# A change to a kernel

A Trainium2 kernel in Tile. Each change is traced through the code before it is run; then its result is given, and at the end why.

## The inputs

From the reference program:

~~~python
D_MODEL = 1024
BATCH = 1
SEQ = 2048
DEPTH = 1
D_INNER = D_MODEL
HEAD_DIM = 64
N_HEADS = D_INNER // HEAD_DIM
N_MIXERS = 2
GRID_W = 64
NA_ROWS = 8
NA_COLS = 16
NA_QBLOCK = 16
NA_KBLOCK = NA_QBLOCK + NA_COLS
DIL_PAIRS = ((128, 1), (512, 4), (2048, 16))
N_DIL_GROUPS = len(DIL_PAIRS)
RMS_EPS = 1e-6
NEG_INF = -1e30
kernel_name = "hybrid_natten_dilated_encoder"
_drawn_inputs = setup_inputs
def setup_inputs(seed: int = 0) -> dict:
    key = jax.random.key(seed)
    ks = jax.random.split(key, 10)
    f32 = jnp.float32
    n_in_a = 4 * D_INNER
    n_in_b = (3 * N_DIL_GROUPS + 1) * D_INNER
    return {
        "x": jax.random.normal(ks[0], (BATCH, SEQ, D_MODEL), f32),
        "norm_0": 1.0 + 0.02 * jax.random.normal(ks[1], (D_MODEL,), f32),
        "w_in_0": jax.random.normal(ks[2], (D_MODEL, n_in_a), f32) * D_MODEL ** -0.5,
        "rpb_0": 0.02 * jax.random.normal(ks[3], (N_HEADS, 2 * NA_ROWS - 1, 2 * NA_COLS - 1), f32),
        "w_out_0": jax.random.normal(ks[4], (D_INNER, D_MODEL), f32) * D_INNER ** -0.5,
        "norm_1": 1.0 + 0.02 * jax.random.normal(ks[5], (D_MODEL,), f32),
        "w_in_1": jax.random.normal(ks[6], (D_MODEL, n_in_b), f32) * D_MODEL ** -0.5,
        "w_out_1": jax.random.normal(ks[7], (D_INNER, D_MODEL), f32) * D_INNER ** -0.5,
        "norm_f": 1.0 + 0.02 * jax.random.normal(ks[8], (D_MODEL,), f32),
    }
def setup_inputs(seed=0):
    import zlib
    import numpy as np
    out = dict(_drawn_inputs(seed))
    spreads = {}
    factors = {'norm_0': 8.0, 'rpb_0': 24.106, 'norm_f': 8.985}
    for name, (base, spread) in spreads.items():
        noise = np.random.default_rng([zlib.crc32(name.encode()), seed]).standard_normal(out[name].shape)
        drawn = base * np.exp(spread * noise) if base else spread * noise
        out[name] = __import__('jax').numpy.asarray(drawn.astype(out[name].dtype))
    for name, factor in factors.items():
        out[name] = (out[name] * factor).astype(out[name].dtype)
    return out
~~~

## The kernel

This version passes the check below. Parts that the changes do not touch are left out, as marked.

~~~python
from contextlib import ExitStack
import numpy as np
import concourse.bass as bass
import concourse.tile as tile
from concourse import mybir
from concourse._compat import with_exitstack
from concourse.masks import make_identity
F32 = mybir.dt.float32
F32R = mybir.dt.float32r
BF16 = mybir.dt.bfloat16
I32 = mybir.dt.int32
AF = mybir.ActivationFunctionType
OP = mybir.AluOpType
PSUM = bass.MemoryType.PSUM
DRAM = bass.MemoryType.DRAM
S, D, H, HD = 2048, 1024, 16, 64
ROWS, GW, KH, KW = 32, 64, 8, 16
NK = D // 128
NU = 4 * D // 256
NP = H // 2
EPS = 1e-6
ROOT = (0.703952253, 2.38924456)
ROOT_K = 2 * (2 * ROOT[0]) ** 2
NF_SCALE = -2 * ROOT[0] * 0.375 * ROOT_K ** 2
NEG = -1e30
RES_BUFS, RES_EARLY = 3, 1
KEY_ROWS = [(0, 11), (4, 19), (12, 27), (20, 32)]
ROW_TYPE = [0, 1, 1, 2]
COL_TYPE = [0, 1, 1, 2]
TYPE_N = [(KEY_ROWS[t][1] - KEY_ROWS[t][0]) * 24 for t in (0, 1, 3)]
TAB_AT = [6 * sum(TYPE_N[:t]) for t in range(4)]
EDGE = 8
KINDS = {"q": 0, "k": 4, "v": 8, "g": 12}
def bias_tables(rpb):
    out = []
    for t in range(3):
        T = (0, 1, 3)[t]
        r0, r1 = KEY_ROWS[T]
        for C in (0, 1, 3):
            half, qr, col, strip, kr, kc = np.ogrid[:2, T * 8:T * 8 + 8, :8, :3, r0:r1, :8]
            qc = C * 16 + half * 8 + col
            kc = C * 16 + half * 8 + (strip - 1) * 8 + kc
            rs = np.clip(qr - KH // 2, 0, ROWS - KH)
            cs = np.clip(qc - KW // 2, 0, GW - KW)
            ok = (kr >= rs) & (kr < rs + KH) & (kc >= cs) & (kc < cs + KW)
            dr = np.clip(kr - qr + KH - 1, 0, 2 * KH - 2)
            dc = np.clip(kc - qc + KW - 1, 0, 2 * KW - 2)
            tab = np.where(ok[None], rpb[:, dr, dc], np.float32(NEG)).reshape(NP, 2, 128, -1)
            out += [tab[:, 0], tab[:, 1]]
    return np.concatenate(out, axis=2)
@with_exitstack
def build(ctx, tc, x, xr, xt, wg, tab, w_out, n0, nf, out):
    nc = tc.nc
    ctx.enter_context(tc.manual_schedule())
    dram = ctx.enter_context(tc.tile_pool(name="dram", bufs=1, space=DRAM))
    qd = [dram.tile([128, S], F32, name=f"qd{p}") for p in range(NP)]
    kd = [dram.tile([128, S], F32, name=f"kd{p}") for p in range(NP)]
    sgd = [dram.tile([128, S], F32, name=f"sgd{p}") for p in range(NP)]
    vd = [dram.tile([4, S, 128], F32, name=f"vd{u}") for u in range(2)]
    ogd = [dram.tile([128, 4, NP, 128], F32, name=f"ogd{T}") for T in range(4)]
    def pool(name, bufs):
        p = ctx.enter_context(tc.tile_pool(name=name, bufs=bufs))
        return lambda shape, dt, nm: p.tile(shape, dt, name=nm, tag=name)
    one = ctx.enter_context(tc.tile_pool(name="one", bufs=1))
# ... lines 65 to 71 left out
    def vh(shape, dt, nm):
        if not vhalf:
            t = vp([128, 1024], dt, nm)
            vhalf.extend((t[:, :512], t[:, 512:]))
        return vhalf.pop(0)
# ... lines 77 to 79 left out
    pt = pool("pt", 1)
    emp = pool("emp", 2)
    ep = pool("ep", 2)
    def sixths():
        t = pt([128, 3072], F32R, "sixths")
        return [t[:, i * 512:i * 512 + 512] for i in range(6)]
# ... lines 86 to 88 left out
    tiny = ctx.enter_context(tc.tile_pool(name="tiny", bufs=6))
    banks = ctx.enter_context(tc.tile_pool(name="banks", bufs=8, space=PSUM))
    def bank(n, name):
        return banks.tile([128, n], F32, name=name, tag="bank")
# ... lines 93 to 95 left out
    for _ in range(8):
        nc.tensor.matmul(zp, z[:, :128], z, start=True, stop=True)
    ident = one.tile([128, 128], F32, name="ident")
    make_identity(nc, ident)
    ones = one.tile([128, 128], F32, name="ones")
    nc.vector.memset(ones, 1.0)
    onesr = one.tile([128, 128], F32R, name="onesr")
    rt = one.tile([128, 16], F32, name="rt")
    rth = one.tile([128, 8], F32, name="rth")
    g0 = one.tile([128, NK], F32, name="g0")
    accs = [one.tile([128, 512], F32, name=f"acc{i}") for i in range(2)]
    nc.scalar.dma_start(g0, n0)
    def rsqrt(y, m, n):
        h = tiny.tile([128, 8], I32, name="h")[:, :n]
        a = tiny.tile([128, 8], F32, name="a")[:, :n]
        nc.vector.tensor_scalar(h, m.bitcast(I32), 1, None, op0=OP.arith_shift_right)
        nc.vector.tensor_scalar(y.bitcast(I32), h, -1, 0x5F3759DF, op0=OP.mult, op1=OP.add)
        for _ in range(3):
            nc.vector.tensor_tensor(a, y, y, OP.mult)
            nc.vector.scalar_tensor_tensor(a, a, -0.5, m, op0=OP.mult, op1=OP.mult)
            nc.vector.scalar_tensor_tensor(y, a, 1.5, y, op0=OP.add, op1=OP.mult)
    hh, hl = {}, {}
    rb = {}
    raws, wh, wl, asked_at = {}, {}, {}, {}
    woh, wol = {}, {}
    def load_item(it):
        kind, a, b = it
        t = raws[it] = raw([128, 512], F32, "raw")
        asked_at[it] = now()
        if kind == "w":
            nc.sync.dma_start(t, wg[a[0], :, 512 * b:512 * b + 512])
        else:
            nc.sync.dma_start(t, w_out[a * 128:(a + 1) * 128, b * 512:(b + 1) * 512])
    def use_item(it):
        kind, a, b = it
# ... lines 131 to 138 left out
        else:
            h, l = xs([128, 512], F32R, "woh"), xs([128, 512], F32R, "wol")
            woh[a, b], wol[a, b] = h, l
            nc.scalar.activation(h, t, AF.Copy)
            nc.vector.tensor_tensor(l, t, h.bitcast(F32), OP.subtract)
    rows = {}
    def square(t, half, tile_):
        c = t // 4
        if c not in rows:
            rows[c] = tiny.tile([128, 8], F32, name="ss")
        i = 2 * (t % 4) + half
        nc.scalar.activation(tile_, tile_, AF.Square, accum_out=rows[c][:, i:i + 1])
    def stats(c):
        ss = rows.pop(c)
        m = tiny.tile([128, 8], F32, name="m")[:, :4]
        nc.vector.tensor_tensor(m, ss[:, 0:8:2], ss[:, 1:8:2], OP.add)
        nc.vector.tensor_scalar(m, m, 1.0 / D, EPS, op0=OP.mult, op1=OP.add)
        rsqrt(rt[:, 4 * c:4 * c + 4], m, 4)
        if c < 2:
            nc.vector.tensor_scalar(rth[:, 4 * c:4 * c + 4], rt[:, 4 * c:4 * c + 4], 0.5, None, op0=OP.mult)
    dgs = {}
    def diagonal(c):
        dg = ev([128, 512], F32, "dg")
        for i in range(4):
            nc.vector.tensor_scalar(dg[:, i * 128:(i + 1) * 128], ident, rt[:, 4 * c + i:4 * c + i + 1], None,
                                    op0=OP.mult)
        dgs[c] = h, l = ev([128, 512], F32R, "dgh"), ev([128, 512], F32R, "dgl")
        nc.scalar.activation(h, dg, AF.Copy)
        nc.vector.tensor_tensor(l, dg, h.bitcast(F32), OP.subtract)
    def spread_rstd(c):
        p = bank(512, "prb")
        h, l = dgs.pop(c)
        nc.tensor.matmul(p, onesr, h, start=True, stop=False)
        nc.tensor.matmul(p, onesr, l, start=False, stop=True)
        rb[c] = rbp([128, 512], F32, "rb")
        if c < 2:
            nc.scalar.activation(lay("k", rb[c]), of("k", p), AF.Copy)
        else:
            nc.scalar.activation(rb[c], p, AF.Copy)
    def reorder_rstd(c):
        t = rbp([128, 512], F32, "rb")
        nc.scalar.activation(t.rearrange("p (s r c) -> p s r c", r=8, c=8),
                             rb[c].rearrange("p (r s c) -> p s r c", s=8, c=8), AF.Copy)
        rb[c] = t
    units_two = [(k, j) for j in range(4) for k in "kqg"]
    attending = [False]
    WV = KINDS["v"] + 2, 1
    items = [("w", (WV[0] + a, 1), b) for b in range(4) for a in range(2)]
    items += [("o", a, b) for b in range(2) for a in range(NK)]
    AHEAD = 5
    clock = [0.0]
    runs = [0]
    def now():
        return clock[0] + 26 * runs[0]
    state = dict(used=0, loaded=0, done=8, event=0.0)
    def may_use(it):
        return it[0] != "o" or state["done"] >= 12 + 4 * it[2]
    def load_ahead():
        while state["loaded"] < min(len(items), state["used"] + AHEAD):
            load_item(items[state["loaded"]])
            state["loaded"] += 1
    def consume(n, asked=False, turn=False):
        for _ in range(n):
            load_ahead()
            if attending[0] and not asked and not turn:
                return
            if state["used"] == len(items) or not may_use(items[state["used"]]):
                return
            if attending[0] and now() - asked_at[items[state["used"]]] < 36 and not asked:
                return
            it = items[state["used"]]
            state["used"] += 1
            use_item(it)
    def need(it):
        while it in items[state["used"]:]:
            before = state["used"]
            consume(1, True)
            assert state["used"] > before, (it, items[state["used"]])
    def of(kind, t):
        return t.rearrange("p (r c s) -> p r s c", c=8, s=8) if kind == "k" else t.rearrange("p (n s) -> p s n", s=8)
    def lay(kind, t):
        return t.rearrange("p (r s c) -> p r s c", s=8, c=8) if kind == "k" else t.rearrange("p (s n) -> p s n", s=8)
    later = []
    def store(key, lag, f):
        n = len(later)
        while n and later[n - 1][0] > clock[0] + lag:
            n -= 1
        later.insert(n, (clock[0] + lag, key, f))
    def due(n):
        clock[0] += n
        while later and later[0][0] <= clock[0]:
            later.pop(0)[2]()
    written = set()
    def must(*keys):
        assert all(k in written for k in keys), keys
        for n in range(len(later) - 1, -1, -1):
            if later[n][1] in keys:
                for _ in range(n + 1):
                    later.pop(0)[2]()
                break
    def evac(kind, hp, c, p, then):
        tmp = ev([128, 512], F32, "tmp")
        nc.vector.tensor_tensor(lay(kind, tmp), of(kind, p), lay(kind, rb[c]), OP.mult)
        then.append(lambda: give(kind, hp, c, tmp))
    def give(kind, hp, c, t, bank_=False):
        while sum(e[1][0] in "kqg" for e in later) > 1:
# ... lines 245 to 247 left out
        to, at = (lambda o: lay(kind, o), of(kind, t)) if bank_ else (lambda o: o, t)
# ... lines 249 to 258 left out
    def evac_v(u, t, p):
        v = ev([128, 512], F32, "v")
        nc.scalar.activation(v, p, AF.Copy, scale=rth[:, t:t + 1] if t < 8 else 0.5)
        dst = vd[u].rearrange("h n d -> n h d")[t * 128:t * 128 + 128]
        written.add(("v", u, t))
        store(("v", u, t), 8, lambda: nc.sync.dma_start(dst, v.rearrange("p (h d) -> p h d", h=4)))
# ... lines 265 to 268 left out
    def seven_products(us, c0, X1, also):
        seq = [(n, P) for n in range(len(us)) for P in order7]
        last = len(us) - 1
        A, F, B, U = {}, {}, {}, {}
        made = [0]
        def load_w(n, f):
            A[n, f] = raw([128, 512], F32, "raw")
            k, j = us[n]
            b = 512 * quarter[f]
            nc.sync.dma_start(A[n, f], wg[KINDS[k] + j, :, b:b + 512])
        def form(n, P):
            src = A[n, uses[P][0]]
            F[n, P] = t = wp([128, 2, 512], F32R, "f")
            split_to(t[:, 0], t[:, 1], src, HD ** -0.5 if us[n][0] == "q" else None)
        def sum_(n, f):
            a, b, o = {"S1": ("A21", "A22", OP.add), "S2": ("S1", "A11", OP.subtract),
                       "S3": ("A11", "A21", OP.subtract), "S4": ("A12", "S2", OP.subtract)}[f]
            A[n, f] = xp([128, 512], F32, "s") if f in ("S1", "S2") else A[n, {"S3": "A21", "S4": "A12"}[f]]
            nc.vector.tensor_tensor(A[n, f], A[n, a], A[n, b], o)
# ... lines 288 to 300 left out
        def keep(n):
            kind = us[n][0]
            U[n, 1] = ep([128, 512], F32, "p1")
            nc.scalar.activation(lay(kind, U[n, 1]), of(kind, B[n, 1]), AF.Copy)
        def add(n, i, P):
            kind = us[n][0]
            U[n, i] = xp([128, 512], F32, "u")
            nc.vector.tensor_tensor(lay(kind, U[n, i]), of(kind, B[n, P]), lay(kind, U[n, 1]), OP.add)
        def out_(n, a, c, P, u, then):
            kind, j = us[n]
            tmp = ev([128, 512], F32, "tmp")
            nc.vector.tensor_tensor(lay(kind, tmp), of(kind, B[n, P]), lay(kind, u), OP.add)
            if c0 == 0:
                nc.gpsimd.tensor_tensor(tmp, tmp, rb[c], OP.mult)
            then.append(lambda: give(kind, 2 * j + a, c, tmp))
# ... lines 316 to 358 left out
    def gain(f, k):
        r = 4 * (int(f[1]) - 1) + k
        return g0[:, r:r + 1]
    def load_x(c0, f, k, to, cols=slice(0, 512)):
        r, c = int(f[1]) - 1, int(f[2]) - 1 + c0
        nc.sync.dma_start(to[:, cols], xt[(4 * r + k) * 128:(4 * r + k + 1) * 128, c * 512 + cols.start:c * 512 + cols.stop])
    def normed(f, c, k, t):
        nc.vector.scalar_tensor_tensor(t, t, gain(f, k), rb[c], op0=OP.mult, op1=OP.mult)
    def split_to(h, l, t, scale):
        if scale is None:
            nc.scalar.activation(h, t, AF.Copy)
            nc.vector.tensor_tensor(l, t, h.bitcast(F32), OP.subtract)
        else:
            nc.scalar.activation(h, t, AF.Copy, scale=scale)
            nc.vector.scalar_tensor_tensor(l, t, scale, h.bitcast(F32), op0=OP.mult, op1=OP.subtract)
    VR, W = {}, {}
    def load_v0(u, a, b, t=None, cols=slice(0, 512), by=nc.sync):
        key = u, a, b
        if key not in VR:
            VR[key] = t or raw([128, 512], F32, "raw")
        o = 512 * b
        by.dma_start(VR[key][:, cols], wg[KINDS["v"] + 2 * u + a, :, o + cols.start:o + cols.stop])
# ... lines 381 to 395 left out
    def values_of(X1, u, ts, ks):
        for t in ts:
            if ks[0] == 0:
                ps[t] = bank(512, "pv")
        for k in ks:
            x = X1["B%d%d" % (k // 4 + 1, ts[0] // 4 % 2 + 1)][k % 4]
            h, l = W[u, k // 2][0][:, k % 2], W[u, k // 2][1][:, k % 2]
            for m, (a, b) in enumerate(((x[0], h), (x[0], l), (x[1], h))):
                for t in ts:
                    o = slice(t % 4 * 128, t % 4 * 128 + 128)
                    nc.tensor.matmul(ps[t], a[:, o], b, start=k == 0 and m == 0, stop=k == NK - 1 and m == 2)
                    due(1)
    def fours(p, n, dt):
        t = p([128, n * 512], dt, "four")
        return [t[:, i * 512:i * 512 + 512] for i in range(n)]
    def places_of(slots):
        for a in slots:
            yield from fours(*a, F32R) if isinstance(a, tuple) else [a]
# ... lines 414 to 416 left out
    def stage_one():
# ... lines 418 to 428 left out
        def load(f, k):
            load_x(0, f, k, land[f][k])
        def split(f, t, k, scale=None):
            if f == "T1":
                X1.setdefault(f, []).append((xs([128, 512], F32R, "h"), xs([128, 512], F32R, "l")))
            elif f[0] == "T":
                X1.setdefault(f, []).append((next(slots), next(slots)))
            split_to(*X1[f][k], t, scale and gain(scale, k))
        rows_in = {}
        def load_rows(*hs):
            for t, j in hs:
                rows_in[t, j] = row_at.pop(0)
                nc.sync.dma_start(rows_in[t, j], xr[t * 128:t * 128 + 128, 512 * j:512 * j + 512])
        def square_rows(*hs):
            for t, j in hs:
                row_at.append(rows_in.pop((t, j)))
                square(t, j, row_at[-1])
# ... lines 446 to 592 left out
        def tile_v(t, *do):
            values_of(X1, 1, (t,), range(NK))
            for f in do:
                f()
        def t4():
            for k in range(4):
                d = land["x21"][k]
                nc.vector.scalar_tensor_tensor(d, d, gain("x21", k), land["x11"][k], op0=OP.mult, op1=OP.subtract)
        def some(f, x, *ks):
            return lambda: [split(f, land[x][k], k) for k in ks]
        def slot(*is_):
            return lambda: [ahead(i, -1) for i in is_]
        def t1(*ks):
            return lambda: [split("T1", land["x12"][k], k, "x11") for k in ks]
        v = lambda t: lambda: evac_v(1, t, ps[t])
        tile_v(4, some("T2", "x11", 0, 1, 2, 3))
        tile_v(5, v(4), t4, slot(-9), some("T3", "x22", 0, 1))
        tile_v(6, v(5), some("T3", "x22", 2, 3), slot(-8, -7))
        tile_v(7, v(6), lambda: diagonal(0), some("T4", "x21", 0), slot(-6))
        tile_v(0, v(7), lambda: spread_rstd(0), some("T4", "x21", 1), lambda: diagonal(1))
        tile_v(1, v(0), lambda: spread_rstd(1), t1(0, 1, 2))
        tile_v(2, v(1), t1(3), some("T4", "x21", 2, 3))
        values_of(X1, 1, (3,), (0, 1))
# ... lines 616 to 626 left out
    def stage_two():
# ... lines 628 to 630 left out
        for k in range(4):
            load_x(2, "x22", k, x22[k])
        slots = {"T2": places_of([(emp, 4)] + [(kp, 2)] * 2),
                 "T3": places_of([(sp, 1)] * 2 + sixth),
                 "T4": places_of([(vh, 1)] * 4 + [(emp, 4)])}
        def also(n, i):
            if then:
# ... lines 638 to 661 left out
        def pair(u, ts, *do):
            for b in range(4):
                values_of(X2, u, ts, (2 * b, 2 * b + 1))
                if b < len(do):
                    do[b]()
        def both(*fs):
            return lambda: [f() for f in fs]
        def block(f, x, *ks):
            def g():
                if f not in X2:
                    X2[f] = [(xs([128, 512], F32R, "h"), xs([128, 512], F32R, "l")) for _ in range(4)]
                for k in ks:
                    normed(f, 3, k, x[k])
                    split_to(*X2[f][k], x[k], None)
            return g
        def w(u, b):
            return lambda: [split_v(u, a, b) for a in range(2)]
        def lw(u, *bs):
            return lambda: [load_v0(u, a, b) for b in bs for a in range(2)]
        def v(u, *ts):
            return lambda: [evac_v(u, t, ps[t]) for t in ts]
        def t123(*ks):
            def g():
                for k in ks:
                    a, b, c = x11[k], x12[k], x22[k]
                    e = nc.gpsimd if k == 3 else nc.vector
                    e.tensor_tensor(c, c, b, OP.subtract)
                    e.tensor_tensor(b, b, a, OP.subtract)
                    e.tensor_tensor(a, a, c, OP.add)
            return g
        def t4(*ks):
            def g():
                for k in ks:
                    nc.gpsimd.tensor_tensor(x21[k], x21[k], x11[k], OP.subtract)
            return g
        def form(f, x, *ks):
            def g():
                for k in ks:
                    h, l = next(slots[f]), next(slots[f])
                    X2.setdefault(f, []).append((h, l))
                    split_to(h, l, x[k], None)
            return g
        def t1(*ks):
            def g():
                for k in ks:
                    split_to(*X2["B12"][k], x12[k], None)
                X2["T1"] = X2["B12"]
            return g
        pair(0, (8, 9), both(w(0, 3), lambda: spread_rstd(3)), block("B12", x12, 0, 1), block("B12", x12, 2, 3),
             block("B22", x22, 0, 1))
        pair(0, (10, 11), both(v(0, 8, 9), block("B22", x22, 2, 3)), both(t123(0), t123(3)), t123(1), t123(2))
        pair(0, (12, 13), v(0, 10, 11), form("T3", x22, 0, 1), both(form("T3", x22, 2, 3), lambda: ahead(-9, -1)),
             form("T2", x11, 0, 1))
        pair(0, (14, 15), both(v(0, 12, 13), form("T2", x11, 2, 3), lambda: ahead(-8, -1)), lambda: ahead(-7, -1),
             both(lambda: ahead(-6, -1), lambda: ahead(-5), t1(0, 1)), both(lambda: ahead(-4), lambda: ahead(-3), lambda: ahead(-2)))
        ahead(-1)
        then = [both(v(0, 14, 15), t1(2, 3)), both(t4(0, 1, 2, 3), form("T4", x21, 0)), form("T4", x21, 1, 2), form("T4", x21, 3)]
        run()
        for k in range(NK):
            for c in (2, 3):
                hh[k, c], hl[k, c] = X2["B%d%d" % (k // 4 + 1, c - 1)][k % 4]
    def values_left():
        for t in range(8, 16):
            c, o = t // 4, slice(t % 4 * 128, t % 4 * 128 + 128)
            p = bank(512, "pv")
            if t == 13:
                late_loads()
                for k in range(RES_EARLY):
                    load_res(*turns_[k])
            for k in range(NK):
                if t >= 14 and ready["loaded"] < 2 and og_ready(ready["loaded"]):
                    more_og()
                if t == 15 and k in (4, 7):
                    split_first(k // 7)
                for a in range(2):
                    need(("w", (WV[0] + a, 1), k // 2))
                h, l = wh[k // 2][:, k % 2], wl[k // 2][:, k % 2]
                for m, (x_, w_) in enumerate(((hh[k, c], h), (hh[k, c], l), (hl[k, c], h))):
                    nc.tensor.matmul(p, x_[:, o], w_, start=k == 0 and m == 0, stop=k == NK - 1 and m == 2)
                    yield 1
            state["event"] = clock[0]
            evac_v(1, t, p)
            state["done"] = t + 1
    KT, VT, QT, EM, SG = {}, {}, {}, {}, {}
# ... lines 746 to 748 left out
    N = len(pairs)
    lastp = {T: p for p, T in order}
    def slot(T, p):
        return 7 if p == lastp[T] else p - (p > lastp[T])
    def load_k(p, T):
        r0, r1 = KEY_ROWS[T]
        must(*[("k", p, c) for c in range(r0 // 8, (r1 + 7) // 8)])
        def keys():
            KT[p, T] = t = kp([128, 1024], F32, "kt")
            n0, n1 = max(r0 * GW - EDGE, 0), min(r1 * GW + EDGE, S)
            a = EDGE - (r0 * GW - n0)
            if r0 == 0:
                nc.gpsimd.memset(t[:, :a], 0.0)
            if r1 == ROWS:
                nc.gpsimd.memset(t[:, a + n1 - n0:a + n1 - n0 + EDGE], 0.0)
            nc.sync.dma_start(t[:, a:a + n1 - n0], kd[p][:, n0:n1])
        return keys
    def load_q(p, T):
        must(("q", p, T))
        def queries():
            QT[p, T] = t = qp([128, 512], F32, "qt")
            nc.sync.dma_start(t, qd[p][:, T * 512:T * 512 + 512])
        return queries
    def load_v(p, T):
        r0, r1 = KEY_ROWS[T]
        must(*[("v", p // 4, t) for t in range(r0 // 2, (r1 + 1) // 2)])
        rows = vd[p // 4][p % 4].rearrange("(k s) d -> k s d", s=8)[8 * r0:8 * r1]
        VT[p, T] = t = vp([128, 1024], F32, "vt").rearrange("p (s d) -> p s d", s=8)
        nc.sync.dma_start(t[:8 * (r1 - r0)], rows)
    def load_sg(p, T):
        must(("g", p, T))
        SG[p, T] = sp([128, 512], F32, "sgt")
        nc.sync.dma_start(SG[p, T], sgd[p][:, T * 512:T * 512 + 512])
    def load_tab(p, T):
        ty = ROW_TYPE[T]
        def table():
            n = TYPE_N[ty]
            t = emp([128, 2160], F32, "em")[:, :6 * n]
            for c in range(6):
                EM[p, T, c // 2, c % 2] = t[:, c * n:c * n + n]
            nc.sync.dma_start(t, tab[p, :, TAB_AT[ty]:TAB_AT[ty] + 6 * n])
        return table
    X, PT, O, ST = {}, {}, {}, {}
    def scores(i, between=None):
        p, T, cs = pairs[i]
        r = KEY_ROWS[T][1] - KEY_ROWS[T][0]
        n = r * 24
        kt, qt = KT[p, T], QT[p, T]
        got = []
        for C in cs:
            pst = [bank(n, f"s{s}") for s in range(2)]
            for h in range(2):
                at = EDGE + (2 * C + h - 1) * 8
                for s in range(2):
                    a = slice(s * 64, s * 64 + 64)
                    keys = kt[a, at:at + r * GW].rearrange("p (r c) -> p r c", c=GW)[:, :, :24]
                    nc.tensor.matmul(pst[s][h * 64:h * 64 + 64], qt[a, C * 128 + h * 64:C * 128 + h * 64 + 64],
                                     keys.rearrange("p r (s c) -> p s r c", c=8), start=True, stop=True)
            got.append((C, pst))
        ST[i] = st = tiny.tile([128, 12], F32, name="st")
        for j, (C, pst) in enumerate(got):
            X[i, C] = [xp([128, 512], F32, f"x{s}")[:, :n] for s in range(2)]
            for s in range(2):
                o = 2 * j + s
                nc.vector.tensor_tensor_reduce(X[i, C][s], pst[s], EM[p, T, COL_TYPE[C], s], -1.0, 1e38,
                                               OP.add, OP.min, st[:, o:o + 1])
            if between and j == 0:
                between()
            for s in range(2):
                o = 2 * j + s
                nc.scalar.activation(X[i, C][s], X[i, C][s], AF.Exp, bias=st[:, o:o + 1], scale=-1.0,
                                     accum_out=st[:, 4 + o:5 + o])
    def normalise(i):
        st = ST.pop(i)
        nc.vector.reciprocal(st[:, 8:12], st[:, 4:8])
        for j, C in enumerate(pairs[i][2]):
            for s in range(2):
                o = 8 + 2 * j + s
                nc.gpsimd.tensor_scalar(X[i, C][s], X[i, C][s], st[:, o:o + 1], 1.0, op0=OP.mult, op1=OP.mult)
    def turns(m):
        p, T = order[m]
        k = 8 * (KEY_ROWS[T][1] - KEY_ROWS[T][0])
        PT[m] = t = pt([128, 3072], F32, "pta")
        to = t.rearrange("p (s j c h q) -> p s j c h q", s=2, j=3, c=4, h=2)
        for j in range(3):
            b = [bank(512, f"ph{h}") for h in range(2)]
            at = [x.rearrange("p (s c q) -> p s c q", s=2, c=4) for x in b]
            cs = [[C for C in range(4) if 0 <= 2 * C + h - 1 + j < 8] for h in range(2)]
            for s in range(2):
                for C in range(4):
                    for h in range(2):
                        if C in cs[h]:
                            q = slice(64 * h, 64 * h + 64)
                            nc.tensor.transpose(at[h][:k, s, C], X[2 * m + C // 2, C][s][q, j * k:j * k + k], ident[q, q])
            for h in range(2):
                c = slice(cs[h][0], cs[h][-1] + 1)
                (nc.vector.tensor_copy if h else lambda o, i_: nc.scalar.activation(o, i_, AF.Copy))(
                    to[:k, :, 2 - j, c, h], at[h][:k, :, c])
    def values(m):
        p, T = order[m]
        k = 8 * (KEY_ROWS[T][1] - KEY_ROWS[T][0])
        o = bank(512, "o")
        vt = VT.pop((p, T))
        t = PT.pop(m).rearrange("p (s b q) -> p s b q", s=2, q=64)
        for C in range(4):
            X.pop((2 * m + C // 2, C))
        for strip in range(8):
            g0, g1 = max(strip - 1, 0), min(strip + 1, 7)
            b = 9 * g0 + 8 * (1 - strip)
            for s in range(2):
                nc.tensor.matmul(o[s * 64:s * 64 + 64, g0 * 64:g1 * 64 + 64].rearrange("d (g q) -> d g q", q=64),
                                 vt[:k, strip, s * 64:s * 64 + 64], t[:k, s, b:b + 9 * (g1 - g0) + 1:9],
                                 start=strip == 0, stop=strip == 7, skip_group_check=True)
        og = ev([128, 512], F32, "og")
        nc.vector.tensor_tensor(og, o, SG.pop((p, T)), OP.mult)
        def keep():
            nc.sync.dma_start(ogd[T][:, :, slot(T, p)], og.rearrange("p (i q) -> p i q", i=4))
            written.add(("og", p, T))
            stored_at[p, T] = clock[0]
        def direct():
            t = lp([128, 512], F32R, "last")
            LAST[T] = h, l = t[:, :256], t[:, 256:]
            nc.scalar.activation(h, og[:, :256], AF.Copy)
            nc.vector.tensor_tensor(l, og[:, :256], h.bitcast(F32), OP.subtract)
        if T in (0, 3) and p == lastp[T]:
            store(("last", T), 2, direct)
        store(("og", p, T), 4, keep)
    late = {}
    def late_loads():
        for j in range(2):
            nc.sync.dma_start(accs[j], bass.AP(tensor=nf.tensor, offset=nf.offset + 512 * j,
                                               ap=[[0, 128], [1, 512]]))
            store(("nf", j), 40, lambda j=j: nc.scalar.activation(accs[j], accs[j], AF.Copy, scale=float(D) ** 0.5 * NF_SCALE))
        late["nf"] = accs
    RES, G, Y = {}, {}, {}
    tiles = S // 128
    def parts(n):
        T, i = divmod(n, 4)
        return NK - 1 if T in (0, 3) and i < 2 else NK
    def og_ready(n):
        T = n // 4
        return all(("og", p, T) in written and clock[0] - stored_at[p, T] >= 12 for p in range(NP)
                   if slot(T, p) < parts(n))
    def whole(n):
        return parts(n) == NK or n // 4 in LAST
    def load_og(n):
        T, i = divmod(n, 4)
        must(*[("og", p, T) for p in range(NP) if slot(T, p) < parts(n)])
        if n == 1:
            G[n] = [ep([128, 4, 128], F32, "ograw") for _ in range(2)]
            for j, t in enumerate(G[n]):
                w = min(4 * j + 4, parts(n)) - 4 * j
                nc.sync.dma_start(t[:, :w], ogd[T][:, i, 4 * j:4 * j + w])
            return
        t = (wp if n else mkp)([128, NK, 128], F32, "ograw")
        G[n] = [t[:, :4], t[:, 4:]]
        nc.sync.dma_start(t[:, :parts(n)], ogd[T][:, i, :parts(n)])
    def load_res(n, j):
        RES[n, j] = rbp([128, 512], F32, "xr")
        nc.sync.dma_start(RES[n, j], x[n * 128:n * 128 + 128, 512 * j:512 * j + 512])
    def split_og(n):
        t = G[n]
        state["event"] = clock[0]
        h, l = wp([128, NK, 128], F32R, "gh"), wp([128, NK, 128], F32R, "gl")
        for j in range(2):
            s = slice(4 * j, min(4 * j + 4, parts(n)))
            r = t[j][:, :s.stop - s.start]
            nc.scalar.activation(h[:, s], r, AF.Copy)
            nc.vector.tensor_tensor(l[:, s], r, h[:, s].bitcast(F32), OP.subtract)
        G[n] = [(h[:, i], l[:, i]) for i in range(parts(n))]
        if parts(n) < NK:
            q = slice(n % 4 * 128, n % 4 * 128 + 128)
            G[n].append((LAST[n // 4][0][:, q], LAST[n // 4][1][:, q]))
    squared = [0]
    def add_rows(n, j, ps):
        xr = RES.pop((n, j))
        state["event"] = clock[0]
        if j == 0:
            Y[n] = [], tiny.tile([128, 8], F32, name="st3")
        y, st = (raw if j else ev)([128, 512], F32, "y"), Y[n][1]
        Y[n][0].append(y)
        if n == tiles - 1:
            cut = [slice(0, 256), slice(256, 512)] if j else [slice(0, 512)]
            for s in cut:
                nc.vector.tensor_tensor(y[:, s], ps[:, s], xr[:, s], OP.add)
            for k, s in enumerate(cut):
                to = st[:, (j if k == 0 else 5):(j if k == 0 else 5) + 1]
                nc.scalar.activation(xr[:, s], y[:, s], AF.Square, scale=0.5 ** 0.5, accum_out=to)
            if j == 0:
                nc.vector.tensor_scalar(st[:, 6:7], st[:, 0:1], 0.5 * D * EPS, None, op0=OP.add)
                nc.scalar.activation(st[:, 7:8], st[:, 6:7], AF.Sqrt)
            else:
                nc.vector.tensor_scalar(st[:, 7:8], st[:, 1:2], st[:, 6:7], None, op0=OP.add)
            w = (raw if j else ev)([128, 512], F32, "yw")
            nc.vector.scalar_tensor_tensor(w, y, 0.5 ** 0.5 / NF_SCALE, late["nf"][j], op0=OP.mult, op1=OP.mult)
            Y[n][0][j] = w
            squared[0] += 1
            return
        nc.vector.tensor_tensor(y, ps, xr, OP.add)
        def square():
            nc.scalar.activation(xr, y, AF.Square, scale=0.5 ** 0.5, accum_out=st[:, j:j + 1])
            squared[0] += 1
        store(("y", n, j), 5, square)
    def finish(n):
        y, st = Y[n]
        h, r, a = st[:, 2:3], st[:, 3:4], st[:, 4:5]
        def root():
            if n == tiles - 1:
                nc.scalar.activation(h, st[:, 5:6], AF.Sqrt, bias=st[:, 7:8], scale=1.0)
                nc.vector.reciprocal(r, h)
                return
            nc.vector.tensor_scalar(h, st[:, 0:1], st[:, 1:2], 0.5 * D * EPS, op0=OP.add, op1=OP.add)
            nc.vector.tensor_scalar(a.bitcast(I32), h.bitcast(I32), 1, None, op0=OP.arith_shift_right)
            nc.vector.tensor_scalar(r.bitcast(I32), a.bitcast(I32), -1, 0x5EDFFFF9, op0=OP.mult, op1=OP.add)
            nc.vector.scalar_tensor_tensor(a, r, h, r, op0=OP.mult, op1=OP.mult)
            nc.vector.scalar_tensor_tensor(r, a, 0.5 * ROOT[1], r, op0=OP.subtract, op1=OP.mult)
            nc.vector.scalar_tensor_tensor(a, r, h, r, op0=OP.mult, op1=OP.mult)
            nc.vector.scalar_tensor_tensor(a, a, 10 / (3 * ROOT_K), a, op0=OP.subtract, op1=OP.mult)
            nc.vector.scalar_tensor_tensor(r, a, 5 / ROOT_K ** 2, r, op0=OP.add, op1=OP.mult)
        def scale():
            if n == tiles - 1:
                nc.scalar.activation(y[0], y[0], AF.Copy, scale=r)
                nc.vector.tensor_scalar(y[1], y[1], r, None, op0=OP.mult)
            else:
                for j in range(2):
                    nc.vector.scalar_tensor_tensor(y[j], y[j], r, late["nf"][j], op0=OP.mult, op1=OP.mult)
        def send():
            for j in range(2):
                (nc.scalar if n == tiles - 1 and j == 0 else nc.sync).dma_start(
                    out[n * 128:n * 128 + 128, 512 * j:512 * j + 512], y[j])
        if ended[0]:
            store(("y", n), 12, root)
            store(("y", n), 24, scale)
            store(("y", n), 44, send)
        else:
            roots.append((clock[0] + 8, n, root, scale, send))
    roots = []
    ended = [False]
    def run_roots():
        while roots and (roots[0][0] <= clock[0] or ended[0]):
            _, n, root, scale, send = roots.pop(0)
            root()
            store(("y", n), 9, scale)
            store(("y", n), 27, send)
    turns_ = [(0, 0), (1, 0), (2, 0), (0, 1), (1, 1), (2, 1)] + [(n, j) for n in range(3, tiles) for j in range(2)]
    place = {}
    for k, (n, j) in enumerate(turns_):
        place.setdefault(n, k)
    ready = dict(loaded=0, split=0, res=RES_EARLY)
    late["loaded_at"] = {}
    def more_og():
        n = ready["loaded"]
        load_og(n)
        late["loaded_at"][n] = now()
        ready["loaded"] += 1
    def split_first(n):
        if ready["split"] == n < ready["loaded"] and whole(n):
            split_og(n)
            ready["split"] += 1
    def split_rows():
        n = ready["split"]
        if n < ready["loaded"] and "turn" in ready and place[n] <= ready["turn"] + 3 and now() - late["loaded_at"][n] >= 40 and whole(n) \
                and sum(1 if len(g) == 2 else 2 for g in G.values()) <= 6:
            split_og(n)
            ready["split"] += 1
            return True
    def outputs():
        loaded_at = late["loaded_at"]
        def more_rows():
            load_res(*turns_[ready["res"]])
            ready["res"] += 1
        def ahead(k, i=0):
            n = ready["loaded"]
            if n < tiles and place[n] <= k + 4 and og_ready(n):
                more_og()
            if ready["res"] < min(squared[0] + RES_BUFS, k + 3, len(turns_)):
                more_rows()
            n = ready["split"]
            ready["turn"] = k
            if ended[0] and n < ready["loaded"] and place[n] <= k + 2 and now() - loaded_at[n] >= 28 and whole(n):
                split_og(n)
                ready["split"] += 1
        for k, (n, j) in enumerate(turns_):
            while n >= ready["loaded"]:
                ahead(k)
                if n >= ready["loaded"]:
                    yield None
            while n >= ready["split"]:
                while not whole(ready["split"]):
                    yield None
                split_og(ready["split"])
                ready["split"] += 1
            p = bank(512, "po")
            who = {slot(n // 4, q): q for q in range(NP)}
            for i in range(NK):
                gh, gl = G[n][i]
                q = who[i]
                while (q, j) not in woh:
                    consume(1, True)
                if k < 6 and i % 2 == 0:
                    consume(1)
                nc.tensor.matmul(p, gh, woh[q, j], start=(i == 0), stop=False)
                yield 1
                nc.tensor.matmul(p, gl, woh[q, j], start=False, stop=False)
                yield 1
                nc.tensor.matmul(p, gh, wol[q, j], start=False, stop=(i == NK - 1))
                yield 1
                ahead(k, i)
            while k >= ready["res"]:
                more_rows()
            add_rows(n, j, p)
            if j == 1:
                del G[n]
                finish(n)
    cycles = len(order)
    early, end_of_it = 16, 24
    amount = [early] * 10
    first = 14
    amount[0] -= first / 2
    amount[1] += first
    calm_debt = 6
    amount += [(192 + 546 - sum(amount) - first - end_of_it) / (cycles - 10)] * (cycles - 10) + [end_of_it]
    fill = values_left()
    outs = outputs()
    credit = [0.0]
    alive = [True]
    def feed(n, calm=0):
        credit[0] += n
        while credit[0] > 0 or credit[0] > -calm_debt and clock[0] - state["event"] < calm:
            if alive[0]:
                got = next(fill, None)
                if got is None:
                    alive[0] = False
                    continue
            else:
                got = next(outs, None)
                if got is None:
                    due(max(credit[0], 0.0))
                    credit[0] = min(credit[0], 0.0)
                    return
            credit[0] -= got
            due(got)
    def later_loads(fs, lag, step):
        for k, f in enumerate(fs):
            store(("load",), lag + k * step, f)
    def all_loads():
        while any(e[1][0] == "load" for e in later):
            later.pop(0)[2]()
    def begin(m):
        all_loads()
        if m >= 1:
            later_loads([lambda: load_sg(*order[m - 1])], 1, 0)
        if m < cycles:
            later_loads([lambda: load_v(*order[m])], 4, 0)
        if m + 1 < cycles:
            p, T = order[m + 1]
            later_loads([load_tab(p, T)], 12, 0)
            later_loads([load_k(p, T)], 14, 0)
    def middle(m):
        if m + 1 < cycles:
            later_loads([load_q(*order[m + 1])], 1, 0)
    stage_one()
    stage_two()
    attending[0] = True
    for m in range(cycles + 1):
        a = amount[m] - 10
        begin(m)
        feed(10)
        if m:
            normalise(2 * m - 1)
        middle(m)
        if m:
            for k in range(4):
                if not split_rows():
                    consume(1 + (m == 1 and k < 3), turn=True)
                feed(a * (0.17, 0.17, 0.17, 0.19)[k])
                if k == 1:
                    run_roots()
        else:
            feed(a * 0.7)
        feed(a * 0.3, 8)
        if m:
            turns(m - 1)
        if m == cycles:
            all_loads()
            feed(6)
        else:
            scores(2 * m)
            if m == 0:
                for _ in range(2):
                    consume(1, turn=True)
                    feed(first / 2)
            scores(2 * m + 1, lambda: normalise(2 * m))
        if m:
            values(m - 1)
        runs[0] += 1
    ended[0] = True
    store(("roots",), 8, run_roots)
    while next(outs, 0) != 0:
        due(1)
    due(1e9)
def kernel(**inputs):
    import concourse.bacc as _bacc
    from concourse.bass_utils import run_bass_kernel_spmd as _run
    x = np.asarray(inputs["x"]).reshape(S, D)
    xp = x.reshape(4, 8, 8, 8, D).transpose(0, 2, 1, 3, 4).reshape(S, D)
    xc = x.reshape(ROWS, 8, 8, D).transpose(0, 2, 1, 3).reshape(S, D)
    w = np.asarray(inputs["w_in_0"]).reshape(NK, 128, NU, 256).transpose(2, 1, 0, 3)
    wg = np.array([w[u] if KINDS["v"] <= u < KINDS["g"] else w[u].reshape(128, NK, 2, 128).transpose(0, 2, 1, 3).reshape(128, NK, 256)
                   for u in range(NU)]).reshape(NU, 128, 2 * D)
    arrays = {
        "x": np.ascontiguousarray(xp),
        "xr": np.ascontiguousarray(xc),
        "xt": np.ascontiguousarray(xc.T),
        "wg": np.ascontiguousarray(wg),
        "tab": np.ascontiguousarray(bias_tables(np.asarray(inputs["rpb_0"]))),
        "w_out": np.ascontiguousarray(np.asarray(inputs["w_out_0"])),
        "n0": np.ascontiguousarray(np.asarray(inputs["norm_0"]).reshape(NK, 128).T),
        "nf": np.ascontiguousarray(np.asarray(inputs["norm_f"])),
    }
    nc = _bacc.Bacc("TRN2", target_bir_lowering=False, num_devices=1, dynamic_dma_scratch_size=2048)
    args = [nc.dram_tensor(f"in_{n}_dram", a.shape, mybir.dt.from_np(a.dtype), kind="ExternalInput").ap()
            for n, a in arrays.items()]
    args.append(nc.dram_tensor("out_0_dram", (S, D), F32, kind="ExternalOutput").ap())
# ... lines 1173 to 1175 left out
    y = r.results[0]["out_0_dram"].reshape(4, 8, 8, 8, D).transpose(0, 2, 1, 3, 4)
    return np.ascontiguousarray(y).reshape(1, S, D)
~~~

## The check

Each version is built for the chip and then run in the instruction-level simulator with its race detector on. The run must end, and the outputs must be finite and agree with the reference within bounds. A version can fail by a data race, a semaphore race, a deadlock, NaN or inf, wrong values, a read of memory that it has not written, or a refusal by the build. The simulator fills memory that was never written with NaN and refuses most reads of bytes that still belong to an earlier tile. Tile gives a tile its slot at its first write; tiles of one tag take their slots in the order in which the code first writes them, while other ready work may be reordered; a deadlock over slots is found when the kernel is built. The race detector takes semaphore waits and drains, with what follows from them, as order. Queue order serves between TensorE's matmuls and transposes, except in the row-tile case below; on another engine it does not order a compute instruction's write after an earlier compute instruction's read, whatever the distance. It also counts as data races, when nothing orders them, two engines on one PSUM bank and 32-partition quadrant, reads included; two matmuls from different row tiles of one tiling mode into one bank and quadrant; and two Pool instructions in which different Q7 cores both read or both write the same 16 partitions, the cores being counted from each operand's start partition. A wait on an engine's compute instruction covers its earlier compute instructions. Most reads of SBUF or PSUM bytes last written under another tensor's name are refused, padding included.

## Change 1, to the kernel above

~~~diff
--- before.py
+++ after.py
@@ -19,16 +19,13 @@
 NU = 4 * D // 256
 NP = H // 2
 EPS = 1e-6
-ROOT = (0.703952253, 2.38924456)
-ROOT_K = 2 * (2 * ROOT[0]) ** 2
-NF_SCALE = -2 * ROOT[0] * 0.375 * ROOT_K ** 2
 NEG = -1e30
 RES_BUFS, RES_EARLY = 3, 1
 KEY_ROWS = [(0, 11), (4, 19), (12, 27), (20, 32)]
 ROW_TYPE = [0, 1, 1, 2]
-COL_TYPE = [0, 1, 1, 2]
+BLOCKS = [(0, 7), (1, 2), (3, 4), (5, 6)]
 TYPE_N = [(KEY_ROWS[t][1] - KEY_ROWS[t][0]) * 24 for t in (0, 1, 3)]
-TAB_AT = [6 * sum(TYPE_N[:t]) for t in range(4)]
+TAB_AT = [4 * sum(TYPE_N[:t]) for t in range(4)]
 EDGE = 8
 KINDS = {"q": 0, "k": 4, "v": 8, "g": 12}
 def bias_tables(rpb):
@@ -36,10 +33,11 @@
     for t in range(3):
         T = (0, 1, 3)[t]
         r0, r1 = KEY_ROWS[T]
-        for C in (0, 1, 3):
+        for C in (0, 1):
             half, qr, col, strip, kr, kc = np.ogrid[:2, T * 8:T * 8 + 8, :8, :3, r0:r1, :8]
-            qc = C * 16 + half * 8 + col
-            kc = C * 16 + half * 8 + (strip - 1) * 8 + kc
+            block = np.array(BLOCKS[C])[half]
+            qc = block * 8 + col
+            kc = (block + strip - 1) * 8 + kc
             rs = np.clip(qr - KH // 2, 0, ROWS - KH)
             cs = np.clip(qc - KW // 2, 0, GW - KW)
             ok = (kr >= rs) & (kr < rs + KH) & (kc >= cs) & (kc < cs + KW)
@@ -783,10 +781,10 @@
         ty = ROW_TYPE[T]
         def table():
             n = TYPE_N[ty]
-            t = emp([128, 2160], F32, "em")[:, :6 * n]
-            for c in range(6):
+            t = emp([128, 1440], F32, "em")[:, :4 * n]
+            for c in range(4):
                 EM[p, T, c // 2, c % 2] = t[:, c * n:c * n + n]
-            nc.sync.dma_start(t, tab[p, :, TAB_AT[ty]:TAB_AT[ty] + 6 * n])
+            nc.sync.dma_start(t, tab[p, :, TAB_AT[ty]:TAB_AT[ty] + 4 * n])
         return table
     X, PT, O, ST = {}, {}, {}, {}
     def scores(i, between=None):
@@ -798,11 +796,12 @@
         for C in cs:
             pst = [bank(n, f"s{s}") for s in range(2)]
             for h in range(2):
-                at = EDGE + (2 * C + h - 1) * 8
+                b = BLOCKS[C][h]
+                at = EDGE + (b - 1) * 8
                 for s in range(2):
                     a = slice(s * 64, s * 64 + 64)
                     keys = kt[a, at:at + r * GW].rearrange("p (r c) -> p r c", c=GW)[:, :, :24]
-                    nc.tensor.matmul(pst[s][h * 64:h * 64 + 64], qt[a, C * 128 + h * 64:C * 128 + h * 64 + 64],
+                    nc.tensor.matmul(pst[s][h * 64:h * 64 + 64], qt[a, b * 64:b * 64 + 64],
                                      keys.rearrange("p r (s c) -> p s r c", c=8), start=True, stop=True)
             got.append((C, pst))
         ST[i] = st = tiny.tile([128, 12], F32, name="st")
@@ -810,7 +809,7 @@
             X[i, C] = [xp([128, 512], F32, f"x{s}")[:, :n] for s in range(2)]
             for s in range(2):
                 o = 2 * j + s
-                nc.vector.tensor_tensor_reduce(X[i, C][s], pst[s], EM[p, T, COL_TYPE[C], s], -1.0, 1e38,
+                nc.vector.tensor_tensor_reduce(X[i, C][s], pst[s], EM[p, T, int(C > 0), s], -1.0, 1e38,
                                                OP.add, OP.min, st[:, o:o + 1])
             if between and j == 0:
                 between()
@@ -836,10 +835,10 @@
             cs = [[C for C in range(4) if 0 <= 2 * C + h - 1 + j < 8] for h in range(2)]
             for s in range(2):
                 for C in range(4):
-                    for h in range(2):
-                        if C in cs[h]:
+                    for h, g in enumerate(BLOCKS[C]):
+                        if g // 2 in cs[g % 2]:
                             q = slice(64 * h, 64 * h + 64)
-                            nc.tensor.transpose(at[h][:k, s, C], X[2 * m + C // 2, C][s][q, j * k:j * k + k], ident[q, q])
+                            nc.tensor.transpose(at[g % 2][:k, s, g // 2], X[2 * m + C // 2, C][s][q, j * k:j * k + k], ident[q, q])
             for h in range(2):
                 c = slice(cs[h][0], cs[h][-1] + 1)
                 (nc.vector.tensor_copy if h else lambda o, i_: nc.scalar.activation(o, i_, AF.Copy))(
@@ -870,7 +869,7 @@
             LAST[T] = h, l = t[:, :256], t[:, 256:]
             nc.scalar.activation(h, og[:, :256], AF.Copy)
             nc.vector.tensor_tensor(l, og[:, :256], h.bitcast(F32), OP.subtract)
-        if T in (0, 3) and p == lastp[T]:
+        if p == lastp[T]:
             store(("last", T), 2, direct)
         store(("og", p, T), 4, keep)
     late = {}
@@ -878,13 +877,13 @@
         for j in range(2):
             nc.sync.dma_start(accs[j], bass.AP(tensor=nf.tensor, offset=nf.offset + 512 * j,
                                                ap=[[0, 128], [1, 512]]))
-            store(("nf", j), 40, lambda j=j: nc.scalar.activation(accs[j], accs[j], AF.Copy, scale=float(D) ** 0.5 * NF_SCALE))
+            store(("nf", j), 40, lambda j=j: nc.scalar.activation(accs[j], accs[j], AF.Copy, scale=(0.5 * D) ** 0.5))
         late["nf"] = accs
     RES, G, Y = {}, {}, {}
     tiles = S // 128
     def parts(n):
         T, i = divmod(n, 4)
-        return NK - 1 if T in (0, 3) and i < 2 else NK
+        return NK - 1 if i < 2 else NK
     def og_ready(n):
         T = n // 4
         return all(("og", p, T) in written and clock[0] - stored_at[p, T] >= 12 for p in range(NP)
@@ -936,11 +935,10 @@
                 nc.scalar.activation(xr[:, s], y[:, s], AF.Square, scale=0.5 ** 0.5, accum_out=to)
             if j == 0:
                 nc.vector.tensor_scalar(st[:, 6:7], st[:, 0:1], 0.5 * D * EPS, None, op0=OP.add)
-                nc.scalar.activation(st[:, 7:8], st[:, 6:7], AF.Sqrt)
             else:
                 nc.vector.tensor_scalar(st[:, 7:8], st[:, 1:2], st[:, 6:7], None, op0=OP.add)
             w = (raw if j else ev)([128, 512], F32, "yw")
-            nc.vector.scalar_tensor_tensor(w, y, 0.5 ** 0.5 / NF_SCALE, late["nf"][j], op0=OP.mult, op1=OP.mult)
+            nc.vector.tensor_tensor(w, y, late["nf"][j], OP.mult)
             Y[n][0][j] = w
             squared[0] += 1
             return
@@ -954,17 +952,11 @@
         h, r, a = st[:, 2:3], st[:, 3:4], st[:, 4:5]
         def root():
             if n == tiles - 1:
-                nc.scalar.activation(h, st[:, 5:6], AF.Sqrt, bias=st[:, 7:8], scale=1.0)
-                nc.vector.reciprocal(r, h)
-                return
-            nc.vector.tensor_scalar(h, st[:, 0:1], st[:, 1:2], 0.5 * D * EPS, op0=OP.add, op1=OP.add)
-            nc.vector.tensor_scalar(a.bitcast(I32), h.bitcast(I32), 1, None, op0=OP.arith_shift_right)
-            nc.vector.tensor_scalar(r.bitcast(I32), a.bitcast(I32), -1, 0x5EDFFFF9, op0=OP.mult, op1=OP.add)
-            nc.vector.scalar_tensor_tensor(a, r, h, r, op0=OP.mult, op1=OP.mult)
-            nc.vector.scalar_tensor_tensor(r, a, 0.5 * ROOT[1], r, op0=OP.subtract, op1=OP.mult)
-            nc.vector.scalar_tensor_tensor(a, r, h, r, op0=OP.mult, op1=OP.mult)
-            nc.vector.scalar_tensor_tensor(a, a, 10 / (3 * ROOT_K), a, op0=OP.subtract, op1=OP.mult)
-            nc.vector.scalar_tensor_tensor(r, a, 5 / ROOT_K ** 2, r, op0=OP.add, op1=OP.mult)
+                nc.scalar.activation(h, st[:, 5:6], AF.Ln, bias=st[:, 7:8], scale=1.0)
+            else:
+                nc.vector.tensor_scalar(a, st[:, 0:1], st[:, 1:2], 0.5 * D * EPS, op0=OP.add, op1=OP.add)
+                nc.scalar.activation(h, a, AF.Ln)
+            nc.scalar.activation(r, h, AF.Exp, scale=-0.5)
         def scale():
             if n == tiles - 1:
                 nc.scalar.activation(y[0], y[0], AF.Copy, scale=r)
@@ -988,8 +980,8 @@
         while roots and (roots[0][0] <= clock[0] or ended[0]):
             _, n, root, scale, send = roots.pop(0)
             root()
-            store(("y", n), 9, scale)
-            store(("y", n), 27, send)
+            store(("y", n), 6, scale)
+            store(("y", n), 24, send)
     turns_ = [(0, 0), (1, 0), (2, 0), (0, 1), (1, 1), (2, 1)] + [(n, j) for n in range(3, tiles) for j in range(2)]
     place = {}
     for k, (n, j) in enumerate(turns_):
@@ -1066,7 +1058,7 @@
     first = 14
     amount[0] -= first / 2
     amount[1] += first
-    calm_debt = 6
+    calm_debt = 4
     amount += [(192 + 546 - sum(amount) - first - end_of_it) / (cycles - 10)] * (cycles - 10) + [end_of_it]
     fill = values_left()
     outs = outputs()
@@ -1110,20 +1102,20 @@
     stage_one()
     stage_two()
     attending[0] = True
+    nc.scalar.preload_act_table_set("natural_log_exp_and_others")
     for m in range(cycles + 1):
         a = amount[m] - 10
         begin(m)
         feed(10)
         if m:
             normalise(2 * m - 1)
+        run_roots()
         middle(m)
         if m:
             for k in range(4):
                 if not split_rows():
                     consume(1 + (m == 1 and k < 3), turn=True)
                 feed(a * (0.17, 0.17, 0.17, 0.19)[k])
-                if k == 1:
-                    run_roots()
         else:
             feed(a * 0.7)
         feed(a * 0.3, 8)
~~~

### Trace

1. Hunks in order.
- Constants: `ROOT`, `ROOT_K`, `NF_SCALE`, `COL_TYPE` go; `BLOCKS` pairs query column blocks anew; `TAB_AT` factor 6 to 4.
- `bias_tables`: two column types, from `BLOCKS[0]` and `BLOCKS[1]`.
- `load_tab`: tag `emp` tile 2160 to 1440 columns, four tables.
- `scores`: key and query offsets from `b`; PSUM `pst[s]`; table index `int(C > 0)`.
- `turns`: transpose target `at[g % 2][:k, s, g // 2]`, two PSUM banks `ph0`, `ph1`.
- `values`, `parts`: the `direct` path (pool `lp`, `LAST`) for all four T.
- `late_loads`, `add_rows`, `root`: new scale of `accs`, Ln then Exp on ScalarE into `st`.
- Lags 9/27 to 6/24, `calm_debt` 4, a table preload, `run_roots()` moved.

2. Tables. `TYPE_N` is [264, 360, 288]. Per row type the host appends 2 types × 2 heads = 4 tables, so `TAB_AT` = [0, 1056, 2496, 3648] matches the width 4 × 912. The widest load is 4 × 360 = 1440, which fills the tile exactly. `EM[p, T, c // 2, c % 2]` follows the host order C, then head. Tag `emp` still holds `(emp, 4)` tiles of 2048 columns, so its slot falls from 2160 to 2048 columns and space shrinks.

3. Is one table right for blocks 1 to 6? For block b, `qc` = 8b + col and `cs` = clip(8b + col − 8, 0, 48). Block 1: 0..7, unclipped. Block 6: 40..47, unclipped. Block 0 clips to 0 and block 7 (48..55) clips to 48. The keys start at 8(b − 1), so mask and `dc` depend only on col for b in 1..6. Blocks 0 and 7 have their own halves in type 0. The index `int(C > 0)` is right.

4. `scores` offsets. `at = EDGE + (b - 1) * 8` runs from 0 (b = 0) to 56 (b = 7), the same set as `2 * C + h` gave; the largest end is 56 + 15 × 64 = 1016 ≤ 1024. The query slice `b * 64` matches the old block index. `pst[s]` is written only from operands on partitions `s * 64`, so each bank has one row tile; h picks output quadrants.

5. `turns`, values. Block g lives at `X[.., C][s]` partitions `64 * h`, where `BLOCKS[C][h] == g`. The condition `g // 2 in cs[g % 2]` equals 0 ≤ g − 1 + j < 8. The target `at[g % 2][.., g // 2]` is the place block g had before, so the copies into `to` and the reads in `values` find every element written. The numbers are correct.

6. `turns`, row tiles. The operands are `X[...][s][q, ...]` and `ident[q, q]` with `q = slice(64 * h, 64 * h + 64)`. The Trainium skill, "TensorE: Matmul & The Clock Gate", states that the row of the tile position follows the start partition of the SBUF operands, and that a transpose is a matmul. So h = 0 is the row tile at partition 0 and h = 1 the one at 64. Before the change the target was `at[h]`: bank `ph0` took only h = 0 and `ph1` only h = 1. Does that hold now? Trip j = 1, where all blocks pass, for one s:
- C = 0: g = 0, h = 0, bank 0; g = 7, h = 1, bank 1.
- C = 1: g = 1, h = 0, bank 1; g = 2, h = 1, bank 0.
- C = 2: g = 3, h = 0, bank 1; g = 4, h = 1, bank 0.
- C = 3: g = 5, h = 0, bank 1; g = 6, h = 1, bank 0.
Bank 1 gets g = 7 from row tile 64 and, as the very next instruction, g = 1 from row tile 0. Bank 0 gets g = 0 from row tile 0 and g = 2 from row tile 64.

7. First trip, j = 0: `cs[0]` = [1, 2, 3], `cs[1]` = [0, 1, 2, 3]. Block 0 is skipped, so the first two transposes are g = 7 (h = 1) into `at[1][:k, 0, 3]` and g = 1 (h = 0) into `at[1][:k, 0, 0]`. Last trip, j = 2: block 7 is skipped, and bank 0 gets g = 0 (h = 0) and g = 2 (h = 1). All outputs cover partitions `:k` with k = 88, 120 or 96, so quadrants 0 to 2 are shared, and all transposes have the same 64-row shape, hence one tiling mode.

8. Does anything order the two? Both are TensorE writes to disjoint columns of one tile, with no explicit dependency printed. Tile gives these two TensorE instructions queue order only, and the check does not accept that across row tiles of one tiling mode on one bank and quadrant. A wait for the `normalise` output of `X` or for the bank's release orders a transpose after other engines, not after the transpose issued just before it. The Trainium skill, "PSUM — Partial Sum Buffer", states that different row tiles cannot use one bank at the same time and that software has to keep them apart. This is a bank conflict at `turns(0)`, in cycle m = 1.

9. `direct` for all T. `LAST[T]` holds `og[:, :256]`, read as `n % 4 * 128` for i < 2: columns 0..255. `slot` returns 7 for `lastp[T]`, the part that `parts` drops. `whole(n)` needs `n // 4 in LAST`; `split_og` for tiles 4 and 8 now waits on it, and the generator yields `None` meanwhile. The definition of `lp` and of `order` is left out, so its slot count for four tiles cannot be tested. The first `direct` comes after `values` of a last pair, later than `turns(0)` at run time.

10. Final norm. The Square with scale √0.5 sums to S/2, so `a` = 0.5·D·(mean + EPS) and `r` = exp(−0.5·ln a). With `accs` scaled by √(0.5·D) the product is y·nf/√(mean + EPS). For the last tile `st[:, 7]` = col 1 + col 6 is written at j = 1, `st[:, 5]` by the second cut, and `w` = y·`accs`; Ln of their sum gives the same. The removed Sqrt into `st[:, 7:8]` was overwritten before any read. Columns 2, 3, 4 are written before they are read, all in SBUF. The Trainium skill, "ScalarE: Activation LUTs", lists exp and ln in `natural_log_exp_and_others` and a budget of 400 ULP for exp, a relative error below 5e-5; it does not give one for ln.

11. Timing. `scale` is stored after `root()` is called, so program order stands. A root is due 8 ticks after `finish`, the deferred `square` 5 ticks after `add_rows`, and `due` pops it first as the clock passes, so `st[:, 1:2]` is written before `root` reads it. The builder's handling of `preload_act_table_set` is not in the printed lines.

12. Weighing. Tables, offsets and the norm close. The `lp` slot count and the preload rest on unprinted lines and decide nothing here. The conflict of steps 6 to 8 arises on every schedule, at the first two transposes of `turns(0)`, and the race detector should report it as two row tiles writing bank `ph1` unordered.

Verdict before the run: it fails with a data race (chance of passing: 7 in 100).

### Result

The version failed with a data race.

~~~text
PsumBankConflict: PSUM bank conflict (core 0): PE WRITE(ph1_5227) and the earlier PE WRITE(ph1_5227) both use PSUM bank 2, partitions 0-31, and nothing orders them: the earlier instruction is PE instruction #2689 and engine PE is only synchronized with PE instructions through #2651. PSUM collision: two Tensor Engine matmuls from different row tiles (stationary operands at SBUF partitions 64 and 0, tiling mode 64x128) write the same PSUM bank quadrant (partitions 0-87 and 0-87) without ordering. The PE array runs different row tiles of one tiling mode concurrently; on trn2 this is NRT error 1004 (PSUM_COLLISION) at 4 or more fp32 columns per matmul and silently wrong sums at 1-2 columns.
Prior Instruction I-5228 :  PE Matmult wait:S[Pool_49]>=48 out=[dt.float32@ph1_5227_set+192:[[512, 88], [1, 64]]] in=[dt.float32@ident_154_set+8256:[[128, 64], [1, 64]], dt.float32@x0_5102_set+32768:[[512, 64], [1, 88]]] start_tensor_calc=True stop_tensor_calc=True is_transpose=True tile_size=(64, 128) tile_position=(64, 0) 
Current Instruction I-5229 :  PE Matmult wait:S[Pool_49]>=50 out=[dt.float32@ph1_5227_set:[[512, 88], [1, 64]]] in=[dt.float32@ident_154_set:[[128, 64], [1, 64]], dt.float32@x0_5108_set:[[512, 64], [1, 88]]] start_tensor_calc=True stop_tensor_calc=True is_transpose=True tile_size=(64, 128) tile_position=(0, 0) 
~~~

## Trying a fix

Steps 6 to 8 found this: `ph1_5227` at column 192 is block 7 from partition 64, and at column 0 block 1 from partition 0. A repair must make each block's half equal its parity. Reversing the inner pairs in `BLOCKS` does so without extra copies.

~~~diff
--- before.py
+++ after.py
@@ -24,5 +24,5 @@
 KEY_ROWS = [(0, 11), (4, 19), (12, 27), (20, 32)]
 ROW_TYPE = [0, 1, 1, 2]
-BLOCKS = [(0, 7), (1, 2), (3, 4), (5, 6)]
+BLOCKS = [(0, 7), (2, 1), (4, 3), (6, 5)]
 TYPE_N = [(KEY_ROWS[t][1] - KEY_ROWS[t][0]) * 24 for t in (0, 1, 3)]
 TAB_AT = [4 * sum(TYPE_N[:t]) for t in range(4)]
~~~

Half 0 now holds blocks 0, 2, 4, 6 and half 1 holds 7, 1, 3, 5, so `at[g % 2]` equals `at[h]` and each bank has one row tile. Host tables and `scores` read the same list, and inner blocks share one table. Instruction and tile counts stay. The failing version was already built, so slots and the preload are likely sound; a later race or wrong values in the `LAST` or Ln path remain the risk. Chance of passing: 85 in 100.

The patched version passed the check.

The run confirms that one row tile per bank ends the conflict and that the tables, the softmax and the Ln and Exp norm stay within the bounds; the patched version was not run on a chip. The patch cures the fault and adds no wait. It is not the only repair, as "must" before the patch suggests: a separate bank for each row tile, or a semaphore wait between the row tiles, would also order or separate them. It gives up nothing of the change: blocks 0 and 7 still share a tile, and the inner blocks keep their pairs, with the halves exchanged.

## Why change 1 failed

The Trainium skill, "PSUM — Partial Sum Buffer", gives the rule: different row tiles may not use one bank at once, and software must separate them. Disjoint columns do not help. The earlier kernel was protected by `at[h]`, one row tile per bank. On a chip (not run) an error is to be expected: the page reports error 1004 from 4 fp32 columns per matmul, and these write 64.

The trace in hindsight. The forecast was right. Steps 6 to 8 decided it, and step 7 named the reported pair exactly. Step 9 rested on the left-out `lp` and `order`, and step 11 on the unprinted handling of `preload_act_table_set`; both said so. The failing version built, and the patched version keeps those lines and passes, so both doubts are settled for the build and the simulator. The Ln and Exp norm of step 10 also stays within the check's bounds there. Step 11 gave the order of `run_roots` alone: once `ended[0]` is set, `finish` stores `root`, `scale` and `send` together at lags 12, 24 and 44, so `scale` is stored before `root()` is called; the lags still keep the order. The trace named no second fault, and the run showed none.

To carry over. When a change re-indexes which PSUM bank a row-tiled (32- or 64-row) transpose or matmul writes, list for each bank the start partitions of the operands that feed it. Two row tiles of one tiling mode on one bank and quadrant need a bank or quadrant each, or a semaphore wait or an explicit drain between them, even at disjoint columns.
